# A change to a kernel

A Trainium2 kernel in Tile. Each change is traced through the code before it is run; then its result is given, and at the end why.

## The inputs

From the reference program:

~~~python
D_MODEL = 1024
BATCH = 1
SEQ = 512
DEPTH = 1
DEC_BATCH = 8
DEC_SEQ = 4
PAST_LEN = 512
PAGE_SIZE = 128
HEAD_DIM = 64
N_ATTN_HEADS = D_MODEL // (2 * HEAD_DIM)
N_GDN_HEADS = D_MODEL // (2 * HEAD_DIM)
ATTN_WIDTH = N_ATTN_HEADS * HEAD_DIM
GDN_WIDTH = N_GDN_HEADS * HEAD_DIM
DILATED_PATTERNS = ((128, 1), (512, 4), (2048, 16))
MAX_WINDOW = 2048
T5_BUCKETS = 32
T5_MAX_EXACT = T5_BUCKETS // 2
T5_MAX_DIST = MAX_WINDOW
CONV_WIDTH = 4
GDN_CHUNK = 64
D_FF = 2816
IN_COLS = 3 * ATTN_WIDTH + 3 * GDN_WIDTH + GDN_WIDTH + 2 * N_GDN_HEADS
LN_EPS = 1e-5
RMS_EPS = 1e-6
kernel_name = 'hymba_dilated_gdn_macaron_deepnorm_step'
~~~

The reference program's inputs, by name, type and shape:

~~~text
x_prompt: float32 [1, 512, 1024]
x_sample: float32 [8, 4, 1024]
cache_attn_k: float32 [1, 8, 512, 8, 64]
cache_attn_v: float32 [1, 8, 512, 8, 64]
state_gdn: float32 [1, 8, 8, 64, 64]
state_conv: float32 [1, 8, 3, 1536]
rel_bias: float32 [32, 8]
ln1_g: float32 [1, 1024]
ln1_b: float32 [1, 1024]
ffn1_w_gate: float32 [1, 1024, 2816]
ffn1_w_up: float32 [1, 1024, 2816]
ffn1_w_down: float32 [1, 2816, 1024]
w_in: float32 [1, 1024, 3600]
w_out: float32 [1, 1024, 1024]
gdn_conv_w: float32 [1, 4, 1536]
gdn_a_log: float32 [1, 8]
gdn_dt_bias: float32 [1, 8]
gdn_norm_w: float32 [1, 64]
ln2_g: float32 [1, 1024]
ln2_b: float32 [1, 1024]
ffn2_w_gate: float32 [1, 1024, 2816]
ffn2_w_up: float32 [1, 1024, 2816]
ffn2_w_down: float32 [1, 2816, 1024]
ln3_g: float32 [1, 1024]
ln3_b: float32 [1, 1024]
~~~

## The kernel

This version passes the check below. Parts that the changes do not touch are left out, as marked.

~~~python
import math
from contextlib import ExitStack
import numpy as np
import concourse.bass as bass
import concourse.tile as tile
from concourse import mybir
from concourse._compat import with_exitstack
from concourse.tile_scheduler_rust import get_on_chip_tiles_read_by_instruction as tiles_read
from concourse.tile_scheduler_rust import get_on_chip_tiles_written_by_instruction as tiles_written
F32 = mybir.dt.float32
F32R = mybir.dt.float32r
I32 = mybir.dt.int32
AF = mybir.ActivationFunctionType
ALU = mybir.AluOpType
AX = mybir.AxisListType
PSUM = bass.MemoryType.PSUM
DRAM = bass.MemoryType.DRAM
D = 1024
SEQ = 512
NB = 8
NT = 4
TOK = SEQ + NB * NT
HT = TOK // 2
H = 8
E = 64
FF = 2816
PARTS = ((0, 4), (4, 4), (8, 4), (12, 4), (16, 6))
LEAD_Q = 7
W = 512
HALVES = ((0, 256), (256, 288))
TILES = (((0, 128), (128, 128)), ((256, 128), (384, 128), (512, 32)))
NEG = -1.0e30
SLOTS = 63
LIGHT = 0.95
DF = 1.42
VL = 644
def constants():
# ... lines 38 to 51 left out
    four = lambda a: np.tile(f(a), (4, 1))
# ... lines 53 to 71 left out
def bucket_rows():
    d = 515 - np.arange(VL)
    n = np.maximum(d, 0)
    nf = np.maximum(n, 1).astype(np.float32)
    large = 16 + (np.log(nf / np.float32(16)) / np.float32(math.log(2048 / 16)) * np.float32(16)).astype(np.int32)
    bucket = np.where(n < 16, n, np.minimum(large, 31))
    c = (d <= 128).astype(np.int32) + ((d % 4 == 0) & (d <= 512)) + (d % 16 == 0)
    c = np.where(d < 0, 0, c)
    r = np.zeros((33, VL), np.float32)
    r[bucket, np.arange(VL)] = 1
    r[32] = np.where(c > 0, np.log(np.maximum(c, 1).astype(np.float32)), np.float32(NEG))
    return r
CONST, OFFS = constants()
BUCKET = bucket_rows()
class Weave:
    def __init__(self, banks, make, slots):
        self.free = [(0.0, i, tag) for tag, n in banks.items() for i in range(n)]
        self.make, self.slots, self.tags, self.got = make, slots, {}, []
        self.clock, self.posted, self.lanes, self.now, self.light = {}, {}, [], 0.0, 0.0
    def post(self, key):
        self.posted[key] = self.now
    def add(self, *gens, first=False):
        for g in gens:
            lane = [g, self.now, None]
            self.lanes.insert(0 if first else len(self.lanes), lane)
            self.step(lane, None)
    def bank(self):
        i, tag = self.got.pop()
        b = self.make(tag)
        self.tags[id(b)] = i, tag, b
        return b
    def step(self, lane, sent):
        self.now = lane[1]
        try:
            lane[2] = lane[0].send(sent)
        except StopIteration:
            lane[2] = None
# ... lines 109 to 176 left out
def trunk(ctx, tc, slots, x_prompt, x_sample, cache_k, cache_v, state_gdn, state_conv, rel_bias,
# ... lines 178 to 181 left out
    V, S, PE, GP, SY = nc.vector, nc.scalar, nc.tensor, nc.gpsimd, nc.sync
    alpha = 2.0 ** 0.25
    cp = ctx.enter_context(tc.tile_pool(name="cp", bufs=1))
    wp = ctx.enter_context(tc.tile_pool(name="wp", bufs=4))
    gp = ctx.enter_context(tc.tile_pool(name="gp", bufs=1))
    sp = ctx.enter_context(tc.tile_pool(name="sp", bufs=2))
    ps = ctx.enter_context(tc.tile_pool(name="ps", bufs=1, space=PSUM))
    dp = ctx.enter_context(tc.tile_pool(name="dp", bufs=1, space=DRAM))
    named = []
    def G(cols=TOK, dt=F32):
        tag = f"g{slots[len(named)]}" if slots else "g"
        t = gp.tile([128, TOK], dt, name="g", tag=tag, bufs=1 if slots else SLOTS)
        named.append(t.name)
        return t[:, :cols]
    def after(x, y):
        tc.add_manual_dep(x.ins, y.ins.name,
                          mybir.DependencyInfo(mybir.DependencyClass.NoSync, mybir.DependencyReason.DATA),
                          reason="issue order")
        return x
    turn = {"A": 0, "B": 0}
    in_bank, before = {}, {}
    def BK(tag="B"):
        if tag in turn:
            turn[tag] += 1
            tag += str(turn[tag] % 4)
        t = ps.tile([128, 512], F32, name="bank", tag=tag)
        before[t.name], in_bank[tag] = in_bank.get(tag), t.name
        return t
    scanned, wrote, readers = [0], {}, {}
    def scan():
        new = [i for b in nc.cur_f.blocks for i in b.instructions]
        for i in new[scanned[0]:]:
            for t in tiles_read(i):
                readers.setdefault(t.name, []).append(i)
            for t in tiles_written(i):
                wrote[t.name], readers[t.name] = i, []
        scanned[0] = len(new)
    def together(steps):
# ... lines 220 to 247 left out
        for n, w in need.items():
            if n not in mine and w.engine != first.ins.engine:
                tc.add_manual_dep(first.ins, n, mybir.DependencyInfo(mybir.DependencyClass.Sync, mybir.DependencyReason.DATA),
                                  reason="starts with the others")
    def small(cols, name, parts=128, bufs=2):
        return sp.tile([128, cols], F32, name=name, tag=name, bufs=bufs)[:parts]
    def dram(ap, offset, dims):
        return bass.AP(tensor=ap.tensor, offset=ap.offset + offset, ap=dims)
    last_mm = [None]
    def mm(out, l, r, start=True, stop=True, again=False):
        return PE.matmul(out, l, r, start=start, stop=stop, skip_group_check=again)
    def split(h, l, f, pool=False):
        S.copy(h, f)
        (GP if pool else V).tensor_tensor(l, f, h.bitcast(F32), op=ALU.subtract)
    cst = cp.tile([128, CONST.shape[1]], F32, name="cst")
    SY.dma_start(cst[:, :128], consts_in[:, :128])
    def C(name):
        o, n = OFFS[name]
        return cst[:, o:o + n]
    idt = C("ident")
    zero, bank = G(128), BK()
# ... lines 269 to 271 left out
    VU = cp.tile([128, 4, 512], F32, name="vu")
    fill = []
    def pull():
        while fill:
            try:
                return next(fill[0])
            except StopIteration:
                fill.pop(0)
    XF = [G(TOK) for _ in range(8)]
    XQ = {}
    X = []
    def xq(k, hf):
        return tuple(XQ[part, hf, k // 2][:, k % 2 * HT:k % 2 * HT + HT] for part in range(2))
    def put_x(k, hf, src=None):
        for part in range(2):
            if (part, hf, k // 2) not in XQ:
                XQ[part, hf, k // 2] = G(TOK, F32R)
        split(*xq(k, hf), XF[k][:, HT * hf:HT * hf + HT] if src is None else src)
    def load_x(hf, between=None):
        xt = {}
        for kk in range(2):
            if kk and between:
                between()
            for t0, n in TILES[hf]:
                t = xt[kk, t0] = G(512)
                src = x_prompt[0, t0:t0 + n] if t0 < SEQ else x_sample.rearrange("b t d -> (b t) d")
                SY.dma_start(t[:n], src[:, kk * 512:kk * 512 + 512])
        return xt
    def turn_x(hf, xt):
        h0, hn = HALVES[hf]
        for k in range(8):
            pt = BK()
            for t0, n in TILES[hf]:
                PE.transpose(pt[:, t0 - h0:t0 - h0 + n], xt[k // 4, t0][:n, (k % 4) * 128:(k % 4) * 128 + 128], idt[:n, :n])
            if hf:
                put_x(k, 1, pt[:, HT - h0:hn])
            (S.copy if k % 2 else V.tensor_copy)(XF[k][:, h0:h0 + hn], pt[:, :hn])
            if not hf:
                put_x(k, 0)
    gb = cp.tile([128, 4, 8], F32, name="gb")
    cw = cp.tile([128, 4, 12], F32, name="cw")
    nw = cp.tile([128, 1], F32, name="nw")
    hd = cp.tile([128, 2, 8], F32, name="hd")
    wba = G(256).rearrange("p (k m) -> p k m", k=8)
    rb = cp.tile([33, 8], F32, name="rb")
    bvec = dp.tile([8, VL], F32, name="bvec")
    brep = dp.tile([8, 128, VL], F32, name="brep")
    srow = dp.tile([32, 516], F32, name="srow")
    XS = [G(384).rearrange("p (c n) -> p c n", c=6) for _ in range(2)]
    def xs(c):
        return XS[c // 6][:, c % 6]
    def prepare():
# ... lines 324 to 334 left out
        for hp in range(2):
# ... lines 336 to 342 left out
        for q in range(2):
# ... lines 344 to 346 left out
            yield
            pb = BK()
            mm(pb[:8, :322], rb, oh[:33])
            bs = G(322)
            V.tensor_copy(bs[:8], pb[:8, :322])
            SY.dma_start(bvec[:, q * 322:q * 322 + 322], bs[:8])
        for h in range(8):
# ... lines 354 to 367 left out
    def WB(i):
        return wp.tile([128, 8, 256], F32, name=f"wf{i % 2}", bufs=1)
    def load_w(i, w, k0, nk, m0):
        f = WB(i)[:, :nk]
        load_cols(f, w, k0, m0)
        return f
    def load_cols(f, w, k0, m0):
        nk, nm = f.shape[1:]
        return SY.dma_start(f, w[k0 * 128:(k0 + nk) * 128, m0:m0 + nm].rearrange("(k p) m -> p k m", p=128))
    def halve(f, mi, pool=False):
        nk = f.shape[1]
        h = wp.tile([128, 8, 128], F32R, name="wh")[:, :nk]
        l = wp.tile([128, 8, 128], F32R, name="wl")[:, :nk]
        split(h, l, f[:, :, mi * 128:mi * 128 + 128], pool)
        return [(h[:, k], l[:, k]) for k in range(nk)]
# ... lines 383 to 397 left out
    def product(out, ws, rh, rl):
        n = len(ws)
        for k, (wh, wl) in enumerate(ws):
            mm(out, wh, rh(k), k == 0, False)
            mm(out, wh, rl(k), False, False)
            last_mm[0] = mm(out, wl, rh(k), False, k == n - 1)
    def rsqrt(out, x, scratch, steps=3, pool=False):
# ... lines 405 to 407 left out
        V.tensor_scalar(y.bitcast(I32), x.bitcast(I32), 1, None, op0=ALU.arith_shift_right)
        V.tensor_scalar(y.bitcast(I32), y.bitcast(I32), -1, 0x5F3759DF, op0=ALU.mult, op1=ALU.add)
        for it in range(steps):
            o = out if it == steps - 1 else y
            if pool:
                GP.tensor_tensor(a, y, y, op=ALU.mult)
# ... lines 414 to 420 left out
    class Norm:
        def __init__(self, R, hf, eps):
            self.R, self.hf, self.eps = R, hf, eps
            self.tiles = TILES[hf]
            self.banks, self.psum = {}, {}
            self.st = [small(18, "lnst", bufs=6).rearrange("p (a b) -> p a b", a=3) for _ in self.tiles]
        def stats(self, g, take=None):
            k0, k1 = ((0, 4), (4, 7), (7, 8))[g]
            for i, (t0, n) in enumerate(self.tiles):
                w0 = min(t0, TOK - 128)
                if k0 % 4 == 0:
                    self.banks[i, k0 // 4], self.psum[i] = G(512), take.pop(0) if take else BK("B")
                x, pt = self.banks[i, k0 // 4], self.psum[i]
                for k in range(k0, k1):
                    PE.transpose(pt[:, k % 4 * 128:k % 4 * 128 + 128], self.R[k][:, w0:w0 + 128], idt)
                cols = slice(k0 % 4 * 128, k0 % 4 * 128 + (k1 - k0) * 128)
                S.copy(x[:, cols], pt[:, cols])
                V.bn_stats(self.st[i][:, g], x[:, cols])
        def aggregate(self):
            n = len(self.tiles)
            mv = self.mv = small(12, "lnmv").rearrange("p (a b) -> p a b", a=4)
            for i in range(n):
                V.bn_aggr(mv[:, :2, i], self.st[i])
            V.tensor_scalar(mv[:, 3, :n], mv[:, 0, :n], -1.0, None, op0=ALU.mult)
        def scale(self):
            n = len(self.tiles)
            mv = self.mv
            V.tensor_scalar(mv[:, 1, :n], mv[:, 1, :n], self.eps, None, op0=ALU.add)
            rsqrt(mv[:, 2, :n], mv[:, 1, :n], "ln")
        def finish(self):
            n = len(self.tiles)
            self.aggregate()
            self.scale()
            V.tensor_mul(self.mv[:, 3, :n], self.mv[:, 3, :n], self.mv[:, 2, :n])
        def rows(self, i):
            t0, n = self.tiles[i]
            lo = t0 - min(t0, TOK - 128)
            return slice(lo, lo + n)
# ... lines 459 to 532 left out
        at = lambda i, part, k: t[i][part][k // 2][:, k % 2 * HT:k % 2 * HT + HT]
        return [lambda k, i=i: (at(i, 0, k), at(i, 1, k)) for i in range(4)]
    def ffn(wg, wu, wd, norm, load_first, pool):
        R = XF
        hid = [None] * 22
        T = []
        silus = {}
        ring, nbuf, sets = [], [2], [0]
        def quarter(src):
            if not ring:
                h, l = (wp.tile([128, 8, 128], F32R, name=x) for x in ("wh", "wl"))
                ring.extend(((h[:, 4:], l[:, 4:]), (h[:, :4], l[:, :4])))
            h, l = ring.pop()
            split(h, l, src)
            return [(h[:, k], l[:, k]) for k in range(4)]
        def product4(out, ws, xs_, start, stop=True):
            for k, (wh, wl) in enumerate(ws):
                xh, xl = xs_(k)
                i = mm(out, wh, xh, start and k == 0, False, again=not start)
                if k == 0 and last_mm[0] is not None:
                    after(i, last_mm[0])
                mm(out, wh, xl, False, False, again=not start)
                last_mm[0] = mm(out, wl, xh, False, stop and k == 3, again=not start)
        class First:
            def load(self):
                self.f = load_first()
            def prep(self):
                self.ws = [tuple(halve(f, mi, pool) for f in self.f) for mi in range(2)]
                yield
# ... lines 562 to 581 left out
        class Pair:
            def __init__(self, w, c, gate):
                self.w, self.c, self.gate = w, c, gate
            def load(self):
                self.f = load_w(nbuf[0], self.w, 0, 8, self.c * 128)
                nbuf[0] += 1
            def prep(self):
                f = self.f
                a11, a12, a21, a22 = f[:, :4, :128], f[:, 4:, :128], f[:, :4, 128:], f[:, 4:, 128:]
                s1, s2, s4 = (VU[:, i].rearrange("p (k m) -> p k m", m=128) for i in range(3))
                V.tensor_add(s1, a21, a22)
                V.tensor_sub(s2, s1, a11)
                GP.tensor_tensor(a21, a11, a21, op=ALU.subtract)
                GP.tensor_tensor(s4, a12, s2, op=ALU.subtract)
                self.p = {}
                for i, src in ((1, a11), (6, s2), (5, s1), (7, a21), (2, a12), (3, s4), (4, a22)):
                    self.p[i] = quarter(src)
                    yield
            def run(self):
# ... lines 601 to 612 left out
                times(1, a, True)
                S.copy(p1, a)
                yield
                times(6, b, True)
# ... lines 617 to 649 left out
        def add(o, hf, part, pd):
            r = R[o][:, HT * hf:HT * hf + HT]
            if part == 0:
                V.scalar_tensor_tensor(r, r, 2 * alpha, pd, op0=ALU.mult, op1=ALU.add)
            else:
                V.tensor_add(r, pd, r)
        def hid_of(c0, hf):
            return lambda k: tuple(h[:, HT * hf:HT * hf + HT] for h in hid[c0 + k])
        class Down:
            def __init__(self, part, o):
                self.part, self.o = part, o
            def load(self):
                self.f = [G(512).rearrange("p (k m) -> p k m", k=4) for _ in range(2)]
                for i, f in enumerate(self.f):
                    load_cols(f, wd, PARTS[self.part][0], (self.o + i) * 128)
            def prep(self):
                self.ws = []
                for f in self.f:
                    self.ws.append(quarter(f))
                    yield
            def run(self):
                sets[0] += 1
                for mi in range(2):
                    for hf in range(2):
                        pd = BK("AB"[sets[0] % 2])[:, :HT]
                        product4(pd, self.ws[mi], hid_of(PARTS[self.part][0], hf), True)
                        add(self.o + mi, hf, self.part, pd)
                    yield
        last = len(PARTS) - 1
        stages, waiting = [], []
        for part, (c0, nc_) in enumerate(PARTS):
            for c in range(c0, c0 + nc_, 2):
                for s in (Pair(wg, c, True), Pair(wu, c, False)) if c else (First(),):
                    stages.append(s)
# ... lines 684 to 691 left out
        def preps():
            for n, st in enumerate(stages[1:], 1):
                while loaded[0] < min(n + 2, len(stages) - 1):
                    loaded[0] += 1
                    stages[loaded[0]].load()
                for _ in st.prep():
                    yield
# ... lines 699 to 707 left out
        for o in range(0, 8, 2):
            c0, nc_ = PARTS[last]
            f = load_w(o // 2, wd, c0, nc_, o * 128)
            ws += [halve(f, mi) for mi in range(2)] if o < 4 else halve_pair(f)
        def one(w, o, hf):
            h0, hn = HALVES[hf]
            hs = hid[PARTS[last][0]:]
            pd = BK("A")[:, :hn]
            product(pd, w, lambda k: hs[k][0][:, h0:h0 + hn], lambda k: hs[k][1][:, h0:h0 + hn])
            V.tensor_add(R[o][:, h0:h0 + hn], pd, R[o][:, h0:h0 + hn])
# ... lines 718 to 726 left out
        def steps():
            turn_x(0, xb)
            yield
            yield from prepare()
# ... lines 731 to 733 left out
    x1d = dp.tile([128, 8, TOK], F32, name="x1d")
    def norm1(R, hf):
        if not x1:
            x1.extend((G(TOK, F32R), G(TOK, F32R)) for _ in range(8))
        return layernorm(R, hf, 0, 4e-5, x1, x1d)
# ... lines 739 to 741 left out
    win = w_in[0]
    def evac(eng, out, src):
        if eng == "ACT":
            return S.copy(out, src)
        return V.tensor_copy(out, src)
    raws = G(256)
    halves, KD, KG, YK, QT, IN, ZG, QA, KA, VA, VT, WT = ({} for _ in range(12))
    def use(first, c0):
        def put(mi, hf, bank):
            c = first[0], first[1] + mi
            halves[c, hf] = bank
            wv.post(("half", c, hf))
        return c0, put
    blocks = [use(("c", 4 * i + 2 * j), 1536 + 512 * i + 256 * j) for j, i in ((0, 0), (0, 1), (1, 0), (1, 1), (0, 2), (1, 2))]
    blocks += [use((kind, 2 * j), {"z": 3072, "v": 1024, "q": 0, "k": 512}[kind] + 256 * j)
               for kind, j in (("z", 0), ("z", 1), ("v", 0), ("v", 1), ("q", 0), ("k", 0), ("q", 1), ("k", 1))]
    NBLK = len(blocks)
    LEAD = 1
    wsp = {}
    def weights():
        for n, (c0, _) in enumerate(blocks):
            if n > 1:
                yield "DMA", 2.9
            f = load_w(n if n < 2 else 0, win, 0, 8, c0)
            for mi in range(2):
                if n > LEAD:
                    yield "wait", ("gemm", n - 1 - LEAD, mi)
                h = wp.tile([128, 8, 128], F32R, name="wh")
                l = wp.tile([128, 8, 128], F32R, name="wl")
                fm = f[:, :, mi * 128:mi * 128 + 128]
                yield "ACT", 0.95
                S.copy(h, fm)
                yield "DVE", 1.14
                V.tensor_sub(l, fm, h.bitcast(F32))
# ... lines 776 to 823 left out
    EX = [None]
    def conv(c):
        order = (1, 0) if c % 4 < 2 and c < 8 else (0, 1)
        for hf in order:
# ... lines 828 to 832 left out
            yield "ACT", 0.36 + 0.14 * hf, [bank]
            i = S.copy(xp[:, 3 + 256 * hf:259 + 256 * hf], bank[:, :256])
            if hf:
                S.copy(xs(c)[:, 24:56].rearrange("p (t b) -> p t b", t=4), bank[:, 256:288].rearrange("p (b t) -> p t b", t=4))
                GP.tensor_copy(xs(c)[:, 56:59], xp[:, 512:515])
            if hf == order[0]:
# ... lines 839 to 861 left out
        if c < 8:
            KD[c - 4] = G(512)
        evac(e, KD[c - 4] if c < 8 else VU[:, c - 8], pt)
        wv.post(("raw", c))
        if c > 7:
# ... lines 867 to 910 left out
    bas = cp.tile([128, 5, 2, 8], F32, name="bas")
    beta = cp.tile([128, 5, 8], F32, name="beta")
    gg = cp.tile([128, 5, 8], F32, name="gg")
    ea = cp.tile([128, 8], F32, name="ea")
    gs = cp.tile([32, 8], F32, name="gs")
    bs, ec, ed = (cp.tile([128, 2], F32, name=n) for n in ("bs", "ec", "ed"))
    egc = cp.tile([128, 4, 8], F32, name="egc")
    egs = cp.tile([128, 4, 8], F32, name="egs")
    egd = cp.tile([128, 4, 8], F32, name="egd")
    egl = cp.tile([128, 2, 4, 4], F32, name="egl")
    fk, fe, kn1, rq, rq2, sq0 = (cp.tile([128, 4, 8], F32, name=n) for n in ("fk", "fe", "kn1", "rq", "rq2", "sq0"))
    def gates():
# ... lines 923 to 925 left out
        for hf, (h0, hn) in enumerate(HALVES):
# ... lines 927 to 935 left out
            yield "ACT", 0.36, [p]
            S.copy(bac[:, h0:h0 + hn], p[:, :hn])
        yield "PE", 0.3, 1
        p = wv.bank()
# ... lines 940 to 952 left out
        S.activation(beta, bb, AF.Exp, scale=-1.0)
        S.activation(t2, t2, AF.Exp, scale=-1.0)
        yield "DVE", 0.7
        V.tensor_scalar(t2, t2, 1.0, None, op0=ALU.add)
        V.tensor_scalar(beta, beta, 1.0, None, op0=ALU.add)
# ... lines 958 to 960 left out
        for j in range(4):
            S.copy(bs[32 * j:32 * j + 32], beta[96:128, 4, 2 * j:2 * j + 2])
        yield "DVE", 0.3
        V.scalar_tensor_tensor(t1, t1, 0.0, t2, op0=ALU.max, op1=ALU.add)
# ... lines 965 to 970 left out
        for pp in range(2):
            r = slice(64 * pp, 64 * pp + 64)
            for hp in range(2):
                mm(pe[pp][64 * hp:64 * hp + 64, :16], C("ones")[r, r],
                   gg[r, :4].rearrange("p u (j t) -> p u j t", t=2)[:, :, :, hp])
        pv = p[:, :96].rearrange("p (i u h) -> p i u h", i=3, u=4)
        yield "DVE", 0.3
        gc = small(32, "gc").rearrange("p (u h) -> p u h", u=4)
        V.tensor_copy(gc, pv[:, 0])
        V.tensor_sub(gc, pv[:, 2], gc)
        S.copy(gs, gg[96:128, 4])
        yield "PE", 0.2
        for i, m in enumerate(("incl4", "ones4")):
# ... lines 984 to 988 left out
        yield "ACT", 1.5, [p] + pe
        S.activation(egc, pv[:, 0], AF.Exp)
        S.activation(egs, pv[:, 1], AF.Exp)
        S.activation(egd, gc, AF.Exp)
        for pp in range(2):
# ... lines 994 to 1016 left out
        yield "G", -1
    def decay(j):
        yield "G", 2
        e = yield "DVE|POOL", 0.8
        rg = G(512)
        hs = slice(2 * j, 2 * j + 2)
        (V if e == "DVE" else GP).tensor_tensor(v4(rg), C("incl")[:, None, None, :].to_broadcast([128, 4, 2, 64]),
                                                b64(gg[:, :4, hs]), op=ALU.mult)
        yield "PE", 0.85, 1
        pd = wv.bank()
        mm(pd, C("later"), rg)
        yield "ACT", 0.48, [pd]
        em = EM[j] = G(512)
        EX[0] = S.activation(em, pd, AF.Exp)
        wv.post(("exp", j))
        e = yield "DVE|POOL", 0.8
        (V if e == "DVE" else GP).tensor_tensor(v4(em), v4(em), C("incl")[:, None, None, :].to_broadcast([128, 4, 2, 64]),
                                                op=ALU.mult)
        wv.post(("decay", j))
        yield "G", -1
    EM, SD = {}, {}
    A21 = [G(512) for _ in range(2)]
    svd = dp.tile([2, 2, 4, 4, 2, 32, 32], F32, name="svd")
    xd = dp.tile([2, 2, 4, 4, 2, 32, 32], F32, name="xd")
    xtd = dp.tile([2, 2, 4, 4, 2, 32, 32], F32, name="xtd")
    def b64(ap):
        return ap[:, :, :, None].to_broadcast([128, 4, 2, 64])
    def v4(ap):
        return ap.rearrange("p (u t d) -> p u t d", u=4, t=2)
    def pair(j):
        yield "wait", ("raw", 4 + j)
        yield "G", 4
        q, k = QT[j], YK[j]
        hs = slice(2 * j, 2 * j + 2)
        yield "ACT", 0.55
        sq = G(512)
        S.activation(sq, KD[j], AF.Square)
        yield "DVE", 0.7
        ss = small(8, "dss")
        V.tensor_reduce(ss, v4(sq), axis=AX.X, op=ALU.add)
        V.tensor_scalar(ss, ss, 1e-6, None, op0=ALU.add)
        rr = small(8, "drr")
        yield "POOL", 3.3
# ... lines 1060 to 1069 left out
        e = yield "DVE|POOL", 0.8
        (V if e == "DVE" else GP).tensor_tensor(v4(em), v4(em), b64(f), op=ALU.mult)
        yield "PE", 2.0, 2
        pa = [wv.bank(), wv.bank()]
        for u in range(4):
            for p2 in range(2):
                for hp in range(2):
                    c0 = u * 128 + p2 * 64
                    l = k[64 * hp:64 * hp + 64, c0:c0 + 64]
                    o = pa[hp][64 * p2:64 * p2 + 64]
                    mm(o[:, u * 64:u * 64 + 64], l, l)
                    mm(o[:, 256 + u * 64:256 + u * 64 + 64], l, q[64 * hp:64 * hp + 64, c0:c0 + 64])
        at, it = G(512), G(512)
        pv = [pa[hp].rearrange("p (a u c) -> p a u c", a=2, u=4) for hp in range(2)]
        for hp in range(2):
            yield "DVE", 0.35
            V.tensor_tensor(v4(at)[:, :, hp], pv[hp][:, 0], v4(em)[:, :, hp], op=ALU.mult)
        for hp in range(2):
            yield "DVE", 0.35, [pa[hp]]
            V.tensor_tensor(v4(it)[:, :, hp], pv[hp][:, 1], v4(em)[:, :, hp], op=ALU.mult)
        IN[j] = it
        av = at.rearrange("p (n c) -> p n c", n=8)
        for p2 in range(2):
            for hf in range(2):
                r0 = 64 * p2 + 32 * hf
                SY.dma_start(svd[p2, hf, j].rearrange("u t s c -> s (u t) c"), av[r0:r0 + 32, :, 32 * hf:32 * hf + 32])
        for p2 in range(2):
            r = slice(64 * p2, 64 * p2 + 32)
            GP.tensor_copy(A21[j // 2][r, (j % 2) * 256:(j % 2) * 256 + 256].rearrange("p (n c) -> p n c", n=8),
                           av[r, :, 32:64])
        yield "T", 2.5
        yield "G", -5
        wv.post(("pair", j))
    def query_norms():
        for j in range(4):
            yield "wait", ("pair", j)
        for j in range(4):
            yield "G", 1
            yield "ACT", 0.55
            sq = G(512)
            S.activation(sq, QT[j], AF.Square)
            yield "PE", 0.43, 1
            pt = wv.bank()
# ... lines 1113 to 1115 left out
            ss = small(8, "qss")
            V.tensor_reduce(ss, v4(pt), axis=AX.X, op=ALU.add)
            for p2 in range(2):
                V.tensor_scalar(sq0[64 - 64 * p2:128 - 64 * p2, :, 2 * j:2 * j + 2],
                                ss[64 * p2:64 * p2 + 64].rearrange("p (u t) -> p u t", u=4), 1e-6, None, op0=ALU.add)
            yield "G", -1
        yield "POOL", 3.5
        flat = lambda a: a.rearrange("p u h -> p (u h)")
        rsqrt(flat(rq), flat(sq0), "q", pool=True)
        GP.tensor_tensor(rq2, rq, rq, op=ALU.mult)
        GP.tensor_scalar(rq, rq, E ** -0.5, None, op0=ALU.mult)
        wv.post("query norms")
    def scale(j):
        hs = slice(2 * j, 2 * j + 2)
        yield "wait", ("norms", j)
        for a, c, b, out in ((KD, 4, egc, KG), (VU, 8, kn1, None), (KD, 4, fe, None)):
            yield "wait", ("raw", c + j)
            if out is not None:
                yield "G", 1
                out[j] = G(512)
            yield "POOL", 1.05
            x = VU[:, j] if c == 8 else a[j]
            GP.tensor_tensor(v4(x if out is None else out[j]), v4(x), b64(b[:, :, hs]), op=ALU.mult)
        wv.post(("scaled", j))
    def inverse():
        for j in range(4):
            yield "wait", ("pair", j)
        sx = WB(1).rearrange("p a b -> p (a b)")
        sa = sx[:, :1024].rearrange("p (s c) -> p s c", s=32)
        xx = sx[:, 1024:].rearrange("p (c x) -> p c x", c=32)
        i = SY.dma_start(sa, svd.rearrange("a b j u t s c -> (a b j u t) s c"))
        after(GP.memset(xx, 0.0), i)
        GP.memset(sx[:, 1024:].rearrange("p n -> p n")[:, 0:1024:33], 1.0)
        yield "T", 3.0
        for s in range(31):
            n, m = 31 - s, s + 1
            yield "DVE", 0.25 + n * m * 0.002
            tmp = small(288, "tmp", bufs=4)[:, :n * m].rearrange("p (c x) -> p c x", c=n)
            V.tensor_tensor(tmp, sa[:, s, s + 1:, None].to_broadcast([128, n, m]),
                            xx[:, s:s + 1, :m].to_broadcast([128, n, m]), op=ALU.mult)
            V.tensor_tensor(xx[:, s + 1:, :m], xx[:, s + 1:, :m], tmp, op=ALU.subtract)
        SY.dma_start(xd.rearrange("a b j u t c x -> (a b j u t) c x"), xx)
        yield "DVE", 1.1
        V.tensor_copy(sa, xx.rearrange("p c x -> p x c"))
        SY.dma_start(xtd.rearrange("a b j u t x c -> (a b j u t) x c"), sa)
        yield "T", 2.5
        wv.post("inverse")
    XI = {}
# ... lines 1164 to 1172 left out
        for p2 in range(2):
# ... lines 1174 to 1186 left out
    def solve(j):
# ... lines 1188 to 1194 left out
        py = wv.bank()
# ... lines 1196 to 1203 left out
        for p2 in range(2):
# ... lines 1205 to 1213 left out
        for p2 in range(2):
# ... lines 1215 to 1218 left out
        for u in range(4):
            for hp in range(2):
                c0 = u * 128 + hp * 64
                for p2 in range(2):
                    r = slice(64 * p2, 64 * p2 + 64)
                    mm(pu[r, c0:c0 + 64], tt[r, c0:c0 + 64], VU[r, j, c0:c0 + 64])
        yield "ACT", 0.8, [pu]
        S.copy(VU[:, j], pu)
        yield "PE", 1.3, 2
        pw = [wv.bank(), wv.bank()]
        for u in range(4):
            for hp in range(2):
                c0 = u * 128 + hp * 64
                for p2 in range(2):
                    r = slice(64 * p2, 64 * p2 + 64)
                    mm(pw[p2][64 * hp:64 * hp + 64, u * 64:u * 64 + 64], KG[j][r, c0:c0 + 64], tt[r, c0:c0 + 64])
        w4 = WT[j].rearrange("p (u a c) -> p u a c", u=4, a=2)
        for p2 in range(2):
            yield "ACT", 0.35, [pw[p2]]
            S.copy(w4[:, :, p2], pw[p2][:, :256].rearrange("p (u c) -> p u c", u=4))
        wv.post(("solved", j))
        yield "G", -1
# ... lines 1241 to 1258 left out
    HH = [None] * 8
    HL = [None] * 8
    def recurrence():
# ... lines 1262 to 1264 left out
        ST = sp.tile([128, 4, 64], F32, name="state", bufs=2)
        V.memset(ST, 0.0)
        for u in range(4):
            ou = G(512)
            ov = ou.rearrange("p (j t e) -> p j t e", j=4, t=2)
            for p2 in range(2):
                i = 2 * u + p2
                r = slice(64 * p2, 64 * p2 + 64)
                ro = slice(64 - 64 * p2, 128 - 64 * p2)
                yield "PE", 1.4, 2
                pb = [wv.bank(), wv.bank()]
                for w, rows in ((WT, r), (QT, ro)):
                    for j in range(4):
                        for hp in range(2):
                            rh = slice(64 * hp, 64 * hp + 64)
                            mm(pb[hp][rows, j * 64:j * 64 + 64], w[j][rh, i * 64:i * 64 + 64], ST[rh, j])
                sn = sp.tile([128, 4, 64], F32, name="state", bufs=2)
                GP.tensor_tensor(sn, ST, egl[:, p2, u, :, None].to_broadcast([128, 4, 64]), op=ALU.mult)
                vn = G(512)
                vv = vn.rearrange("p (j t e) -> p j t e", j=4, t=2)
                yield "DVE", 0.7
                for hp in range(2):
                    V.tensor_tensor(vv[r, :, hp], VU[r, :, u * 128 + hp * 64:u * 128 + hp * 64 + 64], pb[hp][r, :256].rearrange("p (j e) -> p j e", j=4),
                                    op=ALU.subtract)
                yield "PE", 0.7, 2
                pk, pi = wv.bank(), wv.bank()
                for j in range(4):
                    for hp in range(2):
                        c0 = u * 128 + hp * 64
                        mm(pk[64 * hp:64 * hp + 64, j * 64:j * 64 + 64], KD[j][r, c0:c0 + 64], vv[r, j, hp])
                yield "DVE", 0.35, [pk]
                V.tensor_tensor(sn, pk[:, :256].rearrange("p (j e) -> p j e", j=4), sn, op=ALU.add)
                ST = sn
                wv.add(chunk_out(u, p2, vv, pb, pi, ov), first=True)
        for hp in range(2):
            GP.dma_start(sg_p[0, 0].rearrange("(j t) d e -> t d j e", t=2)[hp], ST[64 * hp:64 * hp + 64])
        yield "T", 6.0
        yield "G", -15
    def chunk_out(u, p2, vv, pb, pi, ov):
        r = slice(64 * p2, 64 * p2 + 64)
        ro = slice(64 - 64 * p2, 128 - 64 * p2)
        ou = ov.rearrange("p j t e -> p (j t e)")
        yield "PE", 0.7
        for j in range(4):
            for hp in range(2):
                c0 = u * 128 + hp * 64
                mm(pi[ro, (2 * j + hp) * 64:(2 * j + hp) * 64 + 64], IN[j][r, c0:c0 + 64], vv[r, j, hp])
        for hp in range(2):
            yield "DVE", 0.35, [pb[hp]]
            V.tensor_tensor(ov[ro, :, hp], pb[hp][ro, :256].rearrange("p (j e) -> p j e", j=4),
                            egs[ro, u, :].rearrange("p (j t) -> p j t", t=2)[:, :, hp, None].to_broadcast([64, 4, 64]),
                            op=ALU.mult)
        yield "DVE", 0.65, [pi]
        V.tensor_tensor(ou[ro], pi[ro], ou[ro], op=ALU.add)
        if p2 == 0:
            return
        yield "ACT", 0.55
        sq = G(512)
        S.activation(sq, ou, AF.Square)
        yield "DVE", 1.6
        ss = small(8, "oss")
        V.tensor_reduce(ss, sq.rearrange("p (h e) -> p h e", h=8), axis=AX.X, op=ALU.add)
        yield "wait", "query norms"
        V.tensor_mul(ss, ss, rq2[:, u])
        V.tensor_scalar(ss, ss, 1.0 / E ** 2, 1e-6, op0=ALU.mult, op1=ALU.add)
        rr = small(8, "orr")
        rsqrt(rr, ss, "d")
        V.tensor_mul(rr, rr, rq[:, u])
        for j in range(4):
            yield "wait", ("z", j)
        yield "POOL", 1.05
        GP.tensor_tensor(ou.rearrange("p (h e) -> p h e", h=8), ou.rearrange("p (h e) -> p h e", h=8),
                         rr[:, :, None].to_broadcast([128, 8, 64]), op=ALU.mult)
        yield "PE", 0.43, 1
        pt = wv.bank()
        for j in range(4):
            PE.transpose(pt[:, j * 128:j * 128 + 128], ou[:, j * 128:j * 128 + 128], idt)
        for j in range(4):
            yield ("DVE", 0.4) if j < 3 else ("DVE", 0.4, [pt])
            for a in range(2):
                z = ZG[j][:, u * 128 + 64 * a:u * 128 + 64 * a + 64]
                V.tensor_tensor(z, pt[:, j * 128 + 64 - 64 * a:j * 128 + 128 - 64 * a], z, op=ALU.mult)
        wv.post(("delta", u))
    def delta_sample():
# ... lines 1349 to 1358 left out
        for w in wx:
            GP.memset(w, 0.0)
        def place(eng, kind, a, b2, hp, src):
            n0 = 16 * a + 4 * b2
            copy = eng.copy if eng is S else eng.tensor_copy
            o = wx[2 * kind + a][64 * b2:64 * b2 + 64, :, hp]
            for c in range(2):
                n = slice(n0 + 8 * c, n0 + 8 * c + 4)
                copy(o[:, c, :, n], src[:, :, n])
        one, two_, three = G(512), G(512), G(512)
        sq = one[:, :256]
# ... lines 1370 to 1373 left out
        two = C("ones")[:, 0:128:64]
        for i in range(2):
            tr = mm(pn[:, 2 * i:2 * i + 2], sq[:, i * 128:i * 128 + 128], two)
        for hp in range(2):
# ... lines 1378 to 1399 left out
        for hp in range(2):
            yield "DVE", 0.2, [pa[hp]]
            V.tensor_tensor(ai[:, :, hp], pa[hp][:, :64].rearrange("p (a c) -> p a c", a=2), em[:, :, hp], op=ALU.mult)
        x = y
        for it in range(3):
            yield "PE", 0.45, 1
            px = wv.bank()
# ... lines 1407 to 1410 left out
            yield "DVE", 0.4, [px]
            t = (one[:, 256:], one[:, :256], two_[:, 256:])[it].rearrange("p (t w) -> p t w", t=2)
            V.tensor_tensor(t, y, px[:, :256].rearrange("p (t w) -> p t w", t=2), op=ALU.subtract)
            x = t
# ... lines 1415 to 1417 left out
            (V if e == "DVE" else GP).tensor_copy(dup[:, :, b2], x[:, :, 64:])
# ... lines 1419 to 1425 left out
        for hp in range(2):
# ... lines 1427 to 1441 left out
        for kind in range(2):
            for hp in range(2):
                c0 = (2 * kind + hp) * 64
                for bp in range(4):
                    for j in range(4):
                        mm(p1[32 * j:32 * j + 32, c0:c0 + 64], wx[2 * kind + bp // 2][:, bp % 2, hp, j], sts[bp][:, 2 * j + hp],
                           bp == 0, bp == 3)
        vn, o = three[:, 256:384], three[:, 384:]
# ... lines 1450 to 1453 left out
        yield "PE", 0.25, 1
        pi = wv.bank()
        for hp in range(2):
            for j in range(4):
                r = slice(32 * j, 32 * j + 32)
                mm(pi[r, hp * 64:hp * 64 + 64], ai[r, 0, hp], vn[r, hp * 64:hp * 64 + 64])
        yield "DVE", 0.25, [pi]
        V.tensor_tensor(o, pi[:, :128], o, op=ALU.add)
        yield "ACT", 0.25
        sq = one[:, :128]
# ... lines 1464 to 1466 left out
        V.tensor_reduce(s2, hd_(sq), axis=AX.X, op=ALU.add)
# ... lines 1468 to 1472 left out
        V.tensor_tensor(hd_(o), hd_(o), bc(r2), op=ALU.mult)
# ... lines 1474 to 1484 left out
    def split_delta():
# ... lines 1486 to 1490 left out
        for hf, (h0, hn) in enumerate(HALVES):
            yield "wait", ("delta", 1 + 2 * hf)
            for j in range(4):
                hh, hl, z = (a[:, h0:h0 + hn] for a in (HH[4 + j], HL[4 + j], ZG[j]))
                yield "ACT", 0.35
                S.copy(hh, z)
                yield "DVE", 0.35
                V.tensor_sub(hl, z, hh.bitcast(F32))
        yield "G", -4
        wv.post("delta heads")
    def state_sample(kd, vn, sts):
# ... lines 1502 to 1517 left out
            (V if e == "DVE" else GP).tensor_tensor(vm, vn[:, None, :].to_broadcast([128, 4, 128]),
                                                    C("ofb")[:, 4 * a:4 * a + 4, None].to_broadcast([128, 4, 128]), op=ALU.mult)
            vms.append(vm)
        for j in range(4):
            r = slice(32 * j, 32 * j + 32)
            yield "PE", 0.9, 1
            pk = wv.bank()
            for bp in range(4):
                for hp in range(2):
                    for b2 in range(2):
                        c0 = (2 * bp + hp) * 64
                        mm(pk[64 * b2:64 * b2 + 64, c0:c0 + 64], kd[r, hp * 64:hp * 64 + 64],
                           vms[bp // 2][r, 2 * (bp % 2) + b2, hp * 64:hp * 64 + 64])
            for bp in range(4):
                yield ("DVE", 0.25) if bp < 3 else ("DVE", 0.25, [pk])
                sj = sts[bp][:, 2 * j:2 * j + 2]
                V.tensor_tensor(sj, pk[:, 128 * bp:128 * bp + 128].rearrange("p (t e) -> p t e", t=2), sj, op=ALU.add)
        for b in range(8):
            GP.dma_start(sg_s[0, b].rearrange("h d e -> d h e"), sts[b // 2][64 * (b % 2):64 * (b % 2) + 64])
# ... lines 1537 to 1558 left out
    PTS = {}
    BIAS = {}
# ... lines 1561 to 1615 left out
    def values():
        yield "wait", "values"
        yield "wait", ("q", 0)
        for ph, qs in enumerate(((3, 2), (1, 0))):
            for j in range(4):
# ... lines 1621 to 1638 left out
                yield "ACT", 0.35
                S.copy(HH[j][:, cols], po[:, cols])
                yield "DVE", 0.35, [po]
                V.tensor_sub(HL[j][:, cols], po[:, cols], HH[j][:, cols].bitcast(F32))
            wv.post(("prompt", ph))
    KT = {}
# ... lines 1645 to 1664 left out
    VC = {}
# ... lines 1666 to 1679 left out
    def sample(g, qb_):
# ... lines 1681 to 1710 left out
        S.activation(lg, lg, AF.Exp, bias=st[:, 1:2], accum_out=st[:, 2:3])
# ... lines 1712 to 1719 left out
        pt, p2 = wv.bank(), wv.bank()
# ... lines 1721 to 1724 left out
        yield "ACT", 0.55, [pt]
        S.copy(ptt, pt)
        yield "DVE", 0.2, [p2]
        V.tensor_copy(pnt, p2[:, :128])
# ... lines 1729 to 1757 left out
        for hp in range(2):
            r = slice(64 * hp, 64 * hp + 64)
            S.copy(hv[r], pt[r, :128].rearrange("p (b j s t) -> p s j b t", b=4, j=4, s=2)[:, hp])
        for j in range(4):
            yield "wait", ("heads", j)
# ... lines 1763 to 1767 left out
    kn = cp.tile([128, 4, 32], F32, name="kn")
    sb = G(516)
    def sample_bias():
        yield "T", 20.0
        for b in range(4):
            after(SY.dma_start(sb[32 * b:32 * b + 32], srow), last_mm[0])
# ... lines 1774 to 1795 left out
    R, WO = [], {}
    def out_weights():
        yield "wait", "projected"
        for part in (1, 0):
            for q in range(2):
# ... lines 1801 to 1804 left out
                for i in range(2):
# ... lines 1806 to 1808 left out
                    h, l = (wp.tile([128, 8, 128], F32R, name=n).rearrange("p (k a) m -> p k (a m)", a=2) for n in ("wh", "wl"))
                    yield "ACT", 0.95
                    S.copy(h, f[:, :, 256 * i:256 * i + 256])
                    yield "DVE", 1.14
                    V.tensor_sub(l, f[:, :, 256 * i:256 * i + 256], h.bitcast(F32))
# ... lines 1814 to 1816 left out
    def residuals():
        yield "wait", "delta heads"
        yield "G", 8
        for k in range(8):
            yield "DMA", 0.78
            R.append(G(TOK))
            after(SY.dma_start(R[k], x1d[:, k]), last_mm[0])
            wv.post(("R", k))
# ... lines 1825 to 1846 left out
    def out_one(o, hf, p, parts=range(2)):
        h0, hn = HALVES[hf]
        for part in parts:
            for k in range(2 * part, 2 * part + 2):
                wh, wl = WO[0, o][k]
                xh, xl = (a[k][:, h0:h0 + hn] for a in (HH, HL))
                mm(p[:, :hn], wh, xh, k == 0, False)
                mm(p[:, :hn], wh, xl, False, False)
                last_mm[0] = mm(p[:, :hn], wl, xh, False, k == 3)
    def out_add(o, hf, p):
        h0, hn = HALVES[hf]
        r = R[o][:, h0:h0 + hn]
        V.tensor_add(r, p[:, :hn], r)
# ... lines 1860 to 1952 left out
_INS = ["x_prompt", "x_sample", "cache_attn_k", "cache_attn_v", "state_gdn", "state_conv", "rel_bias",
# ... lines 1954 to 1956 left out
_OUTS = [(1, SEQ, D), (NB, NT, D), (1, 1, SEQ, H, E), (1, 1, SEQ, H, E), (1, 1, H, E, E), (1, 1, 3, 3 * W),
         (1, NB, NT, H, E), (1, NB, NT, H, E), (1, NB, H, E, E), (1, NB, 3, 3 * W)]
def program(arrays, slots=None):
    import concourse.bacc as bacc
    nc = bacc.Bacc("TRN2", target_bir_lowering=False, num_devices=1)
    args = [nc.dram_tensor(f"in_{name}", a.shape, mybir.dt.from_np(a.dtype), kind="ExternalInput").ap()
            for name, a in arrays.items()]
    for i, shape in enumerate(_OUTS):
        args.append(nc.dram_tensor(f"out_{i}", shape, F32, kind="ExternalOutput").ap())
    with tile.TileContext(nc, schedule_with_timeline_sim=True) as tc:
        trunk(tc, slots, *args)
    return nc
def kernel(**inputs):
    from concourse.bass_utils import run_bass_kernel_spmd
    arrays = {name: np.ascontiguousarray(inputs[name]) for name in _INS}
    arrays.update(const_masks=CONST, const_buckets=BUCKET)
    try:
        program(arrays)
    except Slots as e:
        slots = e.args[0]
    nc = program(arrays, slots)
    r = run_bass_kernel_spmd(nc, [{f"in_{name}": a for name, a in arrays.items()}], core_ids=[0])
    return tuple(r.results[0][f"out_{i}"] for i in range(len(_OUTS)))
~~~

## The check

Each version is built for the chip and then run in the instruction-level simulator with its race detector on. The run must end, and the outputs must be finite and agree with the reference within bounds. A version can fail by a data race, a semaphore race, a deadlock, NaN or inf, wrong values, a read of memory that it has not written, or a refusal by the build. The simulator fills memory that was never written with NaN and refuses most reads of bytes that still belong to an earlier tile. Tile gives a tile its slot at its first write; tiles of one tag take their slots in the order in which the code first writes them, while other ready work may be reordered; a deadlock over slots is found when the kernel is built.

## Change 1, to the kernel above

~~~diff
--- before.py
+++ after.py
@@ -1035,6 +1035,17 @@
         wv.post(("decay", j))
         yield "G", -1
     EM, SD = {}, {}
+    KX, IX = {}, {}
+    def exchange(to, j, src):
+        if j % 2 == 0:
+            to[j // 2] = G(512)
+        x = to[j // 2][:, j % 2 * 256:j % 2 * 256 + 256].rearrange("p (u c) -> p u c", u=4)
+        for p2 in range(2):
+            S.copy(x[64 - 64 * p2:128 - 64 * p2], v4(src)[64 * p2:64 * p2 + 64, :, 1])
+    def chunk_of(own, exchanged, j, hp, u, p2):
+        if hp:
+            return exchanged[j // 2][64 - 64 * p2:128 - 64 * p2, j % 2 * 256 + u * 64:j % 2 * 256 + u * 64 + 64]
+        return own[j][64 * p2:64 * p2 + 64, u * 128:u * 128 + 64]
     A21 = [G(512) for _ in range(2)]
     svd = dp.tile([2, 2, 4, 4, 2, 32, 32], F32, name="svd")
     xd = dp.tile([2, 2, 4, 4, 2, 32, 32], F32, name="xd")
@@ -1088,6 +1099,10 @@
             yield "DVE", 0.35, [pa[hp]]
             V.tensor_tensor(v4(it)[:, :, hp], pv[hp][:, 1], v4(em)[:, :, hp], op=ALU.mult)
         IN[j] = it
+        if j % 2 == 0:
+            yield "G", 1
+        yield "ACT", 0.6
+        exchange(IX, j, it)
         av = at.rearrange("p (n c) -> p n c", n=8)
         for p2 in range(2):
             for hf in range(2):
@@ -1136,6 +1151,10 @@
             yield "POOL", 1.05
             x = VU[:, j] if c == 8 else a[j]
             GP.tensor_tensor(v4(x if out is None else out[j]), v4(x), b64(b[:, :, hs]), op=ALU.mult)
+        if j % 2 == 0:
+            yield "G", 1
+        yield "ACT", 0.6
+        exchange(KX, j, KD[j])
         wv.post(("scaled", j))
     def inverse():
         for j in range(4):
@@ -1284,14 +1303,13 @@
                 vv = vn.rearrange("p (j t e) -> p j t e", j=4, t=2)
                 yield "DVE", 0.7
                 for hp in range(2):
-                    V.tensor_tensor(vv[r, :, hp], VU[r, :, u * 128 + hp * 64:u * 128 + hp * 64 + 64], pb[hp][r, :256].rearrange("p (j e) -> p j e", j=4),
+                    V.tensor_tensor(vv[(r, ro)[hp], :, hp], VU[r, :, u * 128 + hp * 64:u * 128 + hp * 64 + 64], pb[hp][r, :256].rearrange("p (j e) -> p j e", j=4),
                                     op=ALU.subtract)
-                yield "PE", 0.7, 2
+                yield "PE", 0.45, 2
                 pk, pi = wv.bank(), wv.bank()
                 for j in range(4):
                     for hp in range(2):
-                        c0 = u * 128 + hp * 64
-                        mm(pk[64 * hp:64 * hp + 64, j * 64:j * 64 + 64], KD[j][r, c0:c0 + 64], vv[r, j, hp])
+                        mm(pk[64 * hp:64 * hp + 64, j * 64:j * 64 + 64], chunk_of(KD, KX, j, hp, u, p2), vv[(r, ro)[hp], j, hp])
                 yield "DVE", 0.35, [pk]
                 V.tensor_tensor(sn, pk[:, :256].rearrange("p (j e) -> p j e", j=4), sn, op=ALU.add)
                 ST = sn
@@ -1299,16 +1317,15 @@
         for hp in range(2):
             GP.dma_start(sg_p[0, 0].rearrange("(j t) d e -> t d j e", t=2)[hp], ST[64 * hp:64 * hp + 64])
         yield "T", 6.0
-        yield "G", -15
+        yield "G", -19
     def chunk_out(u, p2, vv, pb, pi, ov):
         r = slice(64 * p2, 64 * p2 + 64)
         ro = slice(64 - 64 * p2, 128 - 64 * p2)
         ou = ov.rearrange("p j t e -> p (j t e)")
-        yield "PE", 0.7
+        yield "PE", 0.45
         for j in range(4):
             for hp in range(2):
-                c0 = u * 128 + hp * 64
-                mm(pi[ro, (2 * j + hp) * 64:(2 * j + hp) * 64 + 64], IN[j][r, c0:c0 + 64], vv[r, j, hp])
+                mm(pi[ro, (2 * j + hp) * 64:(2 * j + hp) * 64 + 64], chunk_of(IN, IX, j, hp, u, p2), vv[(r, ro)[hp], j, hp])
         for hp in range(2):
             yield "DVE", 0.35, [pb[hp]]
             V.tensor_tensor(ov[ro, :, hp], pb[hp][ro, :256].rearrange("p (j e) -> p j e", j=4),
~~~

### Trace

1. The hunks, in order.
 - Hunk 1 adds dicts `KX`, `IX`, and the helpers `exchange` (takes a `G(512)` tile at even j; two ScalarE copies of the odd head into the opposite 64 partitions) and `chunk_of` (a [64, 64] operand, from the own tile for hp 0 and the exchanged tile for hp 1).
 - Hunk 2, in `pair`: a `"G", 1` at even j, then `exchange(IX, j, it)`.
 - Hunk 3, in `scale`: the same for `KX` from `KD[j]`.
 - Hunk 4, in `recurrence`: `vv` is written at rows `(r, ro)[hp]`, and the `pk` matmuls take both operands from those rows.
 - Hunk 5: the G release goes from -15 to -19, and the `pi` matmuls in `chunk_out` take IN/IX and `vv` at rows `(r, ro)[hp]`. The PE estimates go from 0.7 to 0.45.

2. Shapes of `exchange`. `v4(src)` is [128, u 4, t 2, d 64]; `[64*p2:64*p2+64, :, 1]` is [64, 4, 64]. `x` for j=0 is columns 0:256 as (4, 64); for j=1 it is 256:512; for j=3 it is 256:512 of `to[1]`. For p2=0 the source is partitions 0-63 and the output 64-127; for p2=1 the reverse. Both start on a quadrant boundary, the operands are fp32 in SBUF, and there is one input. The unchanged `S.copy(bs[32 * j:32 * j + 32], beta[96:128, ...])` also moves partitions on ScalarE. Nothing is illegal here.

3. Does `chunk_of` fetch the bytes that were stored? For hp=1, p2=0, u=2, j=1 it reads partitions 64-127, columns 256+128 to 256+192 of `to[0]`. `exchange` wrote there `src` partitions 0-63, u=2, t=1, which are columns 320:384. The old operand was `IN[1][0:64, 320:384]`. The data match. For hp=0 it reads `own[j][r, u*128:u*128+64]`, the old slice with hp 0.

4. Who writes KX before it is read, and is it the scaled version? In `scale` the loop ends with `(KD, 4, fe, None)`, where `out is None`, so GpSimd multiplies `KD[j]` in place; `exchange(KX, j, KD[j])` is issued after it and reads the result. `wv.post(("scaled", j))` comes after the copy. The waits in `solve` and at the head of `recurrence` are left out, but the old matmuls already needed the fe-scaled `KD`, which is finished at the same post. For `IX`, `it` is written for both heads before `IN[j] = it`, and `exchange` follows; the post of `("pair", j)` comes later. Tile derives the cross-engine semaphores from these accesses.

5. Could j=1 reach `to[0]` before j=0 creates it? That would be a KeyError while tracing. `pair(1)` starts on `("raw", 5)` and `pair(0)` on `("raw", 4)`; both chunks belong to one block. The scheduling in `Weave` and the starting order of the lanes are left out, so this remains a small possibility without evidence on the page.

6. The G count. Even j takes one for IX (j=0, 2) and one for KX (j=0, 2): four tiles. The release grows by 19-15=4, at the end of `recurrence`, the lane that also accounts for the other long-lived tiles. The sum agrees. Whether the four extra units can stall a lane in `Weave` rests on left-out lines.

7. The `vv` write. For p2=0: hp=0 writes `vv[0:64, :, 0]` and hp=1 writes `vv[64:128, :, 1]`. Inputs are `VU[r, ...]` in SBUF and `pb[hp][r, :256]` in PSUM, so there is one PSUM input and one SBUF input, and the two-SBUF-input quadrant hazard does not arise. The readers take `vv[(r, ro)[hp], j, hp]`, exactly the two written blocks; the other two quarters of `vn` are never read. No NaN enters by this route.

8. The `pk` matmuls. For p2=0: hp=0 has contraction rows 0-63 and output partitions 0-63; hp=1 has rows 64-127 and output partitions 64-127. These are two row tiles into one bank, but into different quadrants: quadrants 0,1 against 2,3. Is that a collision? The Trainium skill, page PSUM, measured the conflict between TensorE writes of different row tiles for one bank × quadrant, and says different quadrants of a bank may be accessed at once; the vendor's guide quoted there is stricter, by bank. The passing `pu[r, ...]` in `solve`, with `tt[r, ...]` and `VU[r, ...]`, has the same diagonal form, and that form ran. On the measured rule `pk` stays clean. For p2=1 the rows are 64-127 into 0-63 and 0-63 into 64-127: again disjoint quadrants.

9. The `pi` matmuls. The line is `mm(pi[ro, (2 * j + hp) * 64:...], chunk_of(IN, IX, j, hp, u, p2), vv[(r, ro)[hp], j, hp])`. With p2=0, `ro` is 64-127.
 - j=0, hp=0: contraction rows 0-63, output `pi[64:128, 0:64]`.
 - j=0, hp=1: contraction rows 64-127, output `pi[64:128, 64:128]`.
 - j=2, hp=0: rows 0-63, output columns 256:320; hp=1: rows 64-127, columns 320:384.
 - j=3, hp=1: rows 64-127, columns 448:512.
 `pi` is one 2 KiB bank, so all eight matmuls alternate between two row tiles and write the same bank in the same quadrants 2 and 3. With p2=1 the quadrants are 0 and 1, and the alternation is the same. Before the change every one had contraction rows `r`, a single row tile.

10. Does anything keep neighbours in step 9 apart? Columns are disjoint, so no data dependency exists, and both are on TensorE, so they have queue order alone. The Trainium skill's TensorE page says matmuls on different row groups run concurrently, starting about 4 ns apart. Its PSUM page says two TensorE writes from different row tiles of one tiling mode into one bank × quadrant raise `PSUM_COLLISION`, measured at four or more fp32 columns per matmul; here each has 64. Software must separate them, and Tile gives queue order only between TensorE instructions, which does not suffice across row tiles. No manual dependency or wait is placed between them; the `yield` precedes the whole loop, and the estimate cut to 0.45 relies on the overlap.

11. Does printed passing code do this anywhere, which would question the reading? In `pair`, rows `64*hp` go to `pa[hp]`; in `recurrence`, rows `rh` go to `pb[hp]`; in `solve`, rows `r` of p2 go to `pw[p2]`; in `gates`, rows of pp go to `pe[pp]`. `state_sample` takes a fresh bank for each row group j. Each has one bank per row tile, or the diagonal form of step 8. The new `pi` is the only printed place with two row tiles in one bank and quadrant.

12. Weighing. Data placement, release totals and operand legality hold in the printed lines. The conflict of step 9 appears in each of the eight `chunk_out` lanes, u=0..3 and p2=0,1, and depends on no rare schedule, since the pairs are adjacent in the code. The lane-order and slot questions of steps 5 and 6 are possible but unsupported. The forecast is a PSUM bank conflict between the hp=0 and hp=1 matmuls into `pi`, first met in the first `chunk_out`. The remaining doubt is whether the check models overlapping row tiles.

Verdict before the run: it fails with a data race (chance of passing: 14 in 100).

### Result

The version failed with a data race.

~~~text
PsumBankConflict: PSUM bank conflict (core 0): PE WRITE(bank_7802) and the earlier PE WRITE(bank_7802) both use PSUM bank 5, partitions 64-95, and nothing orders them: the earlier instruction is PE instruction #4830 and engine PE is only synchronized with PE instructions through #4792. PSUM collision: two Tensor Engine matmuls from different row tiles (stationary operands at SBUF partitions 0 and 64, tiling mode 64x64) write the same PSUM bank quadrant (partitions 64-127 and 64-127) without ordering. The PE array runs different row tiles of one tiling mode concurrently; on trn2 this is NRT error 1004 (PSUM_COLLISION) at 4 or more fp32 columns per matmul and silently wrong sums at 1-2 columns.
Prior Instruction I-7837 :  PE Matmult out=[dt.float32@bank_7802_set+32768:[[512, 64], [1, 64]]] in=[dt.float32@g_7779_set:[[544, 64], [1, 64]], dt.float32@g_5739_set:[[544, 64], [1, 64]]] start_tensor_calc=True stop_tensor_calc=True tile_size=(64, 64) tile_position=(0, 64) 
Current Instruction I-7838 :  PE Matmult out=[dt.float32@bank_7802_set+32832:[[512, 64], [1, 64]]] in=[dt.float32@g_7779_set+34880:[[544, 64], [1, 64]], dt.float32@g_5837_set+34816:[[544, 64], [1, 64]]] start_tensor_calc=True stop_tensor_calc=True tile_size=(64, 64) tile_position=(64, 64) 
~~~

## Trying a fix

Steps 9 and 10 found this fault. bank_7802 is `pi`; I-7837 is the hp 0 matmul and I-7838 the hp 1 matmul of j=0, p2=0. Their operands start at SBUF partitions 0 and 64, and both write bank 5, partitions 64-127. Each row tile needs its own bank.

~~~diff
--- before.py
+++ after.py
@@ -1306,6 +1306,6 @@
                     V.tensor_tensor(vv[(r, ro)[hp], :, hp], VU[r, :, u * 128 + hp * 64:u * 128 + hp * 64 + 64], pb[hp][r, :256].rearrange("p (j e) -> p j e", j=4),
                                     op=ALU.subtract)
-                yield "PE", 0.45, 2
-                pk, pi = wv.bank(), wv.bank()
+                yield "PE", 0.45, 1
+                pk = wv.bank()
                 for j in range(4):
                     for hp in range(2):
@@ -1314,10 +1314,10 @@
                 V.tensor_tensor(sn, pk[:, :256].rearrange("p (j e) -> p j e", j=4), sn, op=ALU.add)
                 ST = sn
-                wv.add(chunk_out(u, p2, vv, pb, pi, ov), first=True)
+                wv.add(chunk_out(u, p2, vv, pb, ov), first=True)
         for hp in range(2):
             GP.dma_start(sg_p[0, 0].rearrange("(j t) d e -> t d j e", t=2)[hp], ST[64 * hp:64 * hp + 64])
         yield "T", 6.0
         yield "G", -19
-    def chunk_out(u, p2, vv, pb, pi, ov):
+    def chunk_out(u, p2, vv, pb, ov):
         r = slice(64 * p2, 64 * p2 + 64)
         ro = slice(64 - 64 * p2, 128 - 64 * p2)
@@ -1326,12 +1326,13 @@
         for j in range(4):
             for hp in range(2):
-                mm(pi[ro, (2 * j + hp) * 64:(2 * j + hp) * 64 + 64], chunk_of(IN, IX, j, hp, u, p2), vv[(r, ro)[hp], j, hp])
+                mm(pb[hp ^ p2][ro, 256 + j * 64:320 + j * 64], chunk_of(IN, IX, j, hp, u, p2), vv[(r, ro)[hp], j, hp])
         for hp in range(2):
-            yield "DVE", 0.35, [pb[hp]]
+            yield "DVE", 0.35
             V.tensor_tensor(ov[ro, :, hp], pb[hp][ro, :256].rearrange("p (j e) -> p j e", j=4),
                             egs[ro, u, :].rearrange("p (j t) -> p j t", t=2)[:, :, hp, None].to_broadcast([64, 4, 64]),
                             op=ALU.mult)
-        yield "DVE", 0.65, [pi]
-        V.tensor_tensor(ou[ro], pi[ro], ou[ro], op=ALU.add)
+        for hp in range(2):
+            yield "DVE", 0.35, [pb[hp ^ p2]]
+            V.tensor_tensor(ov[ro, :, hp], pb[hp ^ p2][ro, 256:].rearrange("p (j e) -> p j e", j=4), ov[ro, :, hp], op=ALU.add)
         if p2 == 0:
             return
~~~

`pb[b]` already takes contraction rows from 64*b; `hp ^ p2` sends the new matmuls of those rows to the same bank, in unused columns 256:512. Thus each such bank sees one row tile. The third bank disappears, and both `pb` banks are released only after their last reads. Addition inputs keep matching partitions. Remaining risks are the altered bank order in `Weave`, the quadrant-separated `pk` pairs and the lane order of step 5; none outweighs the direct cure. Chance of passing: 84 in 100.

The patched version passed the check.

The pass confirms the cure: the colliding matmuls now write `pb[hp ^ p2]`, whose earlier matmuls use the same row tile. It was not run on a chip. "Each row tile needs its own bank" is stricter than the check, since `pk` holds two row tiles in different quadrants and passes; under the by-bank rule `pk` would need mending, and so would the unchanged `pu` in `solve`, which has the same form. An overlap is given up: the `egs` multiply's bank reads wait for these matmuls.

## Why change 1 failed

The rule that decides the case is on the Trainium skill's PSUM page: TensorE writes from different row tiles of one tiling mode into one bank × quadrant collide unless software orders them. Before the change both heads took rows `r`, so every `pi` matmul of a chunk came from a single row tile and queue order was enough.

The failing version would be at fault on a chip too: the skill measured error 1004 at four or more fp32 columns, and here there are 64.

The trace in hindsight. Steps 9 and 10 decided it, by listing the row tile and output quadrants of each `pi` matmul and finding no ordering across row tiles; they hold.

Step 8 accepted `pk` by a reading of quadrants: the skill's clean runs on different quadrants paired two different engines, and the vendor's guide quoted there is stricter, by bank. The patched version keeps `pk` and the check accepts it, which leaves the chip open.

Steps 5 and 6 rested on left-out scheduling lines. The patched version keeps the `KX`/`IX` order and the release of 19, so the check met no fault from either.

To carry over. When a change moves half of a matmul loop's operands to other partitions, list the row tile, PSUM bank and output quadrants of neighbouring matmuls: disjoint columns do not separate two row tiles in one bank quadrant.
